# A change to a kernel

A Trainium2 kernel in raw Bass. Each change is traced through the code before it is run; then its result is given, and at the end why.

## The inputs

From the reference program:

~~~python
D_MODEL = 1024
BATCH = 1
SEQ = 128
DEPTH = 2
DEC_BATCH = 1
DEC_SEQ = 128
PAST_LEN = 128
GRID_W = 64
A_HEADS = 8
A_KV_HEADS = 2
A_HEAD_DIM = 64
A_WINDOW = 128
A_BLOCK = 128
ROPE_BASE = 10000.0
B_HEADS = 4
B_HEAD_DIM = 64
B_DECAY_RANK = 64
B_AAA_RANK = 64
B_GATE_RANK = 128
B_GN_EPS = 64e-5
C_HEADS = 4
C_KEY_DIM = 32
C_VAL_DIM = 64
C_GATE_RANK = 16
C_GATE_NORM = 16.0
C_CHUNK = 64
D_FF = 2816
N_EXPERTS = 8
TOP_K = 2
D_FF_EXPERT = 3584
LN_EPS = 1e-5
DN_ALPHA = (2.0 * DEPTH) ** 0.25
DN_BETA = (8.0 * DEPTH) ** -0.25
A_Q_W = A_HEADS * A_HEAD_DIM
A_KV_W = A_KV_HEADS * A_HEAD_DIM
B_W = B_HEADS * B_HEAD_DIM
C_K_W = C_HEADS * C_KEY_DIM
C_V_W = C_HEADS * C_VAL_DIM
IN_SPLITS = (A_Q_W, A_KV_W, A_KV_W, B_W, B_W, B_W, C_K_W, C_K_W, C_V_W, C_V_W, D_MODEL, D_MODEL, D_MODEL)
IN_W = sum(IN_SPLITS)
NEG_INF = -1e30
F32 = jnp.float32
kernel_name = "hybrid_prefix_swa_rwkv7_gla_diffusion_step"
~~~

The reference program's inputs, by name, type and shape:

~~~text
x_prompt: float32 [1, 128, 1024]
x_sample: float32 [1, 128, 1024]
cache_attn_k: float32 [1, 2, 128, 2, 64]
cache_attn_v: float32 [1, 2, 128, 2, 64]
state_rwkv: float32 [1, 2, 2, 4, 64, 64]
state_gla: float32 [1, 2, 2, 4, 32, 64]
c: float32 [1, 1024]
c_ctx: float32 [1024]
w_ada: float32 [2, 1024, 6144]
b_ada: float32 [2, 6144]
w_in: float32 [2, 1024, 5376]
attn_sink: float32 [2, 8]
rwkv_w0: float32 [2, 2, 256]
rwkv_w_a: float32 [2, 2, 1024, 64]
rwkv_w_b: float32 [2, 2, 64, 256]
rwkv_a0: float32 [2, 2, 256]
rwkv_a_a: float32 [2, 2, 1024, 64]
rwkv_a_b: float32 [2, 2, 64, 256]
rwkv_g_a: float32 [2, 1024, 128]
rwkv_g_b: float32 [2, 128, 256]
rwkv_k_k: float32 [2, 256]
rwkv_k_a: float32 [2, 256]
rwkv_r_k: float32 [2, 4, 64]
rwkv_ln_g: float32 [2, 256]
rwkv_ln_b: float32 [2, 256]
gla_gate_a: float32 [2, 2, 1024, 16]
gla_gate_b: float32 [2, 2, 16, 128]
gla_gate_bias: float32 [2, 2, 128]
gla_norm_g: float32 [2, 64]
w_up_a: float32 [2, 512, 1024]
w_up_b: float32 [2, 256, 1024]
w_up_c: float32 [2, 256, 1024]
w_out: float32 [2, 1024, 1024]
ln1_g: float32 [2, 1024]
ln1_b: float32 [2, 1024]
ln2_g: float32 [2, 1024]
ln2_b: float32 [2, 1024]
ffn_w_gate: float32 [1, 1024, 2816]
ffn_w_up: float32 [1, 1024, 2816]
ffn_w_down: float32 [1, 2816, 1024]
moe_router: float32 [1, 1024, 8]
moe_w_gate: float32 [1, 8, 1024, 3584]
moe_w_up: float32 [1, 8, 1024, 3584]
moe_w_down: float32 [1, 8, 3584, 1024]
~~~

## The kernel

This version passes the check below. Parts that the changes do not touch are left out, as marked.

~~~python
from contextlib import ExitStack
import numpy as np
import concourse.bass as bass
from concourse import mybir
ALU = mybir.AluOpType
ACT = mybir.ActivationFunctionType
AX = mybir.AxisListType
F32 = mybir.dt.float32
U32 = mybir.dt.uint32
I32 = mybir.dt.int32
P = 128
D = 1024
KC = D // P
TOK = 2 * P
L = 2
TW = 256
RING = 6
FF = 2816
FFE = 3584
NE = 8
DENSE_UNITS = FF // TW
EXPERT_UNITS = FFE // TW
# ... lines 23 to 37 left out
LN_EPS = 1e-5
# ... lines 39 to 41 left out
H = P // 2
HALVES = [slice(0, H), slice(H, P)]
# ... lines 44 to 47 left out
ADA_TILES = 6 * D // TW
ADA_FIRST = ADA_TILES // 3
EARLY = [f"ada{n}" for n in range(ADA_FIRST, ADA_TILES)]
# ... lines 51 to 57 stand in the diff
MIX_TILES = [len(m) for m in MIX]
MIX_BASE = [0, MIX_TILES[0], sum(MIX_TILES)]
CST = {}
MOE_TABLES = 664
def build_constants():
    t = np.arange(P)
    row, col = t[:, None], t[None, :]
    parts = []
    def add(name, a):
        CST[name] = (sum(x.shape[1] for x in parts), a.shape[1])
        parts.append(a.astype(np.float32))
# ... lines 69 to 76 left out
    first, second = row < 64, row >= 64
# ... lines 78 to 99 left out
    add("hm64", (t[:, None] // 64 == np.arange(2)[None]))
    add("hm32", (t[:, None] // 32 == np.arange(4)[None]))
    add("iota", np.broadcast_to(t, (P, P)))
    add("ln_eps", np.full((P, 1), LN_EPS))
# ... lines 104 to 109 stand in the diff
    ctx = ExitStack()
    with ctx:
        def sb(name, shape, dt=F32):
            return ctx.enter_context(nc.sbuf_tensor(name, shape, dt))
        used_names = {}
        def sem(name):
            if name not in used_names:
                used_names[name] = ctx.enter_context(nc.semaphore(name))
            return used_names[name]
# ... lines 119 to 126 left out
        hT = sb("hT", [P, KC, TOK])
# ... lines 128 to 140 left out
        glb = sb("glb", [32, 256])
        s0r = sb("s0r", [P, 4, 64])
        s0g = sb("s0g", [P, 2, 64])
        kcT = sb("kcT", [P, P])
        vc = sb("vc", [P, P])
        router = sb("router", [P, KC, NE])
# ... lines 147 to 153 stand in the diff
        passes_i = sb("passes_i", [P, OVER + 2], I32)
        fstate = sb("fstate", [P, 2, 2, P])
        gstate = rowbuf
        bank = [ctx.enter_context(nc.psum_tensor(f"bank{i}", [P, 512], F32)) for i in range(8)]
        def ada_rows(n):
            return bank[0][32 * (n % 4):32 * (n % 4) + 32, 0:TW]
        def C(name):
            a, n = CST[name]
            return cst[:, a:a + n]
        def shaped(v, shape):
            names = "abcdef"[:len(shape)]
            if len(shape) < 2:
                return v
            return v.rearrange(f"p ({' '.join(names)}) -> p {' '.join(names)}",
                               **{k: n for k, n in zip(names[:-1], shape[:-1])})
        def carver(area, size, start=0):
            at = [start]
            def cut(*shape):
                a, n = at[0], int(np.prod(shape))
                assert a + n <= size, (a, n, size)
                at[0] = a + n
                return shaped(area[:, a:a + n], shape)
            return cut
        def bk(i, *shape):
            return shaped(bank[i][:, 0:int(np.prod(shape))], shape)
        cut = carver(mixer, 8192)
# ... lines 180 to 186 left out
        cut = carver(wide, WIDE)
# ... lines 188 to 191 left out
        cut = carver(work, WORK)
# ... lines 193 to 196 left out
        cut = carver(wide, WIDE)
# ... lines 198 to 208 left out
        cut = carver(wide, WIDE, shared)
# ... lines 210 to 213 left out
        cut = carver(work, WORK)
# ... lines 215 to 218 left out
        oc, gsq = cut(512), cut(512)
        sg = carver(wide, WIDE)(2 * len(GATES) - 8, TOK)
# ... lines 221 to 230 stand in the diff
        late_sum += [wide[:, LATE_SLOTS * SLOT + 512 * t:LATE_SLOTS * SLOT + 512 * t + 512] for t in range(6)]
        late_sum += [work[:, 6400 + 512 * t:6912 + 512 * t] for t in range(4)]
        cut = carver(work, WORK)
        hid, sgt = [cut(2, TOK) for _ in range(2)], [cut(2, TOK) for _ in range(2)]
        moe_ring = area[:, 0:MOE_RING * SLOT].rearrange("p (s n) -> p s n", s=MOE_RING)
        accT = carver(area, RING * SLOT + WORK + WIDE, MOE_RING * SLOT)(KC, TOK)
        cut = carver(mixer, 8192)
        hN, xg, selT = cut(2, D), [cut(KC, P) for _ in range(4)], [cut(TOK) for _ in range(4)]
        sel, selg = [cut(2, P) for _ in range(2)], [cut(2, P) for _ in range(2)]
        cut = carver(hT[:, :, :].rearrange("p c n -> p (c n)"), KC * TOK)
        mhid, mhidT, msig = ([cut(TW) for _ in range(2)] for _ in range(3))
        cut = carver(cst, CST["spare"][0] + MOE_TABLES, CST["lv0T0"][0])
# ... lines 243 to 245 left out
        cut = carver(cst, CST["mask0"][0], CST["tri0"][0])
        lg, top8, idxf, gts, pick2, member, slotno = (cut(2, NE) for _ in range(7))
        gap, key, sorted_key, orderf, crowded = cut(2, 2), cut(NE), cut(NE), cut(NSP), cut(NSP)
        ranked, product, excess = cut(NE, NE), cut(2, NE, NE), cut(2, NSP)
        cut = carver(cst, CST["mask0"][0] + 4 * P, CST["mask0"][0] + P)
# ... lines 251 to 261 left out
        def slot2(s):
            return ring[:, s, :].rearrange("p (c n) -> p c n", c=2)
# ... lines 264 to 292 left out
            evac_at[name] = (EVAC[name], n[EVAC[name]])
        EV_ACT, EV_DVE = n["act"], n["dve"]
# ... lines 295 to 307 stand in the diff
            return len(PASSES[q]) == 1
        def unit_tiles(q, i, k):
# ... lines 310 to 329 left out
        def wait_used(eng, q, i, k):
            eng.wait_ge(sem("moe_used"), tile_at[unit_tiles(q, i, k)[-1]] + 1)
# ... lines 332 to 355 left out
        def over_passes(eng):
            eng.wait_ge(sem("passes_known"), 1)
            return eng.value_load(passes_i[0:1, 0:1], min_val=1, max_val=1 + OVER)
        @block.sync
        def _(sp):
# ... lines 361 to 382 left out
            def mixer_tiles(l):
                for i, name in enumerate(MIX[l]):
# ... lines 385 to 393 left out
                    else:
                        sp.wait_ge(sem("dense_gu_used" if s % 3 < 2 else "dense_d_used"),
                                   DENSE_UNITS if s < 3 else DENSE_UNITS - 1)
                    full = sem(f"full{s}")
                    if name in EARLY:
                        n = int(name[3:])
                        src = ins["ada"][n // ADA_TILES, n % ADA_TILES]
                    else:
                        src = weight_tile(l, name)
                    sp.dma_start(ring[:, s, :], src).then_inc(full, 16)
# ... lines 404 to 435 left out
            def moe_load(slot, expert, u, k, full):
                src = moe[:, k, bass.ds(expert * EXPERT_UNITS + u, 1)].rearrange("p u n -> p (u n)")
# ... lines 438 to 450 left out
                    sp.wait_ge(sem("ln_var"), 3)
# ... lines 452 to 488 left out
                            .then_inc(sem("kept"), 16)
# ... lines 490 to 492 left out
                                   gstate[32 * h:32 * h + 32, :, 64 * h:64 * h + 64]).then_inc(sem("kept"), 16)
                pool.wait_ge(sem("kept"), 160 * (l + 1))
        @block.tensor
        def _(pe):
# ... lines 497 to 517 left out
            def ada_turn(g):
# ... lines 519 to 522 left out
                cols = bank[1][:, c:c + 16].rearrange("p (k h s) -> p h k s", k=4, h=2)
# ... lines 524 to 527 left out
                last.then_inc(sem("ada_turned"), 1)
# ... lines 529 to 556 left out
                        pe.wait_ge(sem("mod_read"), 1)
                    if l == 0 and name == "gate0":
                        pe.wait_ge(sem("mod_read"), 2)
# ... lines 560 to 579 left out
            def attention_and_inputs(l):
                evacuated(pe, l, "kv")
                if l == 1:
                    pe.wait_ge(sem("mod_read"), 3)
# ... lines 584 to 600 left out
                for n in range(24):
                    src = pL[:, n // 2, P * (n % 2):P * (n % 2) + P] if n < 16 else pP[:, n - 16, :]
# ... lines 603 to 644 left out
            def rwkv_stream(l, st):
# ... lines 646 to 713 left out
                for d in range(2):
                    pe.wait_ge(sem(f"inv_T{d}"), k * LEVELS)
                    for c in range(2):
# ... lines 717 to 719 left out
                        for i in range(2):
                            h = 2 * c + i
                            for x in HALVES:
                                last = mm(bank[2 + d][x, 64 * h:64 * h + 64], AKQ[d][:, c, 0, i, x],
                                          Vn[:, st, 64 * h:64 * h + 64], start=(st == 0), stop=True,
                                          skip_group_check=True)
# ... lines 726 to 736 left out
                for d in range(2):
                    one, two = HALVES[d], HALVES[1 - d]
# ... lines 739 to 743 left out
                for d in range(2):
                    two = HALVES[1 - d]
# ... lines 746 to 751 left out
                for c in range(2):
                    out = bk(6, 2, P)[:, c, :]
                    if st == 1:
                        for d in range(2):
                            mm(out, s0c[:, 2 * d + c, :, :], KR[d][:, c, 1, :], start=(d == 0), stop=False,
                               skip_group_check=True)
# ... lines 758 to 784 left out
            def norm_and_gla(l):
# ... lines 786 to 808 left out
                for x in range(4):
                    for h in range(4):
                        rows = slice(32 * h, 32 * h + 32)
# ... lines 812 to 832 left out
                    last = mm(bk(4, 2, 256)[:, d, :], K2gn[:, d, :], cv[:, 0, :], start=True, stop=True)
                last.then_inc(sem("gs_done"), 1)
# ... lines 835 to 844 stand in the diff
                    if m in (1, 3, 5):
                        last.then_inc(sem("ln_f"), 1)
                return last
            def rows_outer(l, tiles, src, first_bank, ready=None):
                n = 0
                for name in tiles:
                    s, full = fills[(l, name)]
                    pe.wait_ge(sem(f"full{s}"), full)
                    if ready is not None:
                        pe.wait_ge(sem("merged_ready"), ready + n // 2 + 1)
                    if name == "out3":
                        last_rows(lambda m: bk(first_bank + m // 2, 2, TOK)[:, m % 2, :], slot2(s), src[:, n:n + 2, :]).then_inc(sem("tile_used"), 1)
# ... lines 857 to 864 left out
            def merge(l):
# ... lines 866 to 869 left out
                rows_outer(l, ["up_b"], obT, 4)
                pe.wait_ge(sem("up_read"), 2 * l + 1)
# ... lines 872 to 900 stand in the diff
                    acc(bk(2 * par, 2, TOK)[:, h, :], [(slot8(3 * par)[:, c, P * h:P * h + P], hT[:, c, :])
                                                       for c in range(KC)], h_from=h_from if h == 0 else None)
                    if between:
                        between()
                pe.wait_ge(sem(f"full{3 * par + 1}"), k * 16 + DENSE_FULL[3 * par + 1])
                for h in range(2):
                    last = acc(bk(2 * par + 1, 2, TOK)[:, h, :], [(slot8(3 * par + 1)[:, c, P * h:P * h + P], hT[:, c, :])
                                                                  for c in range(KC)])
# ... lines 909 to 946 stand in the diff
                k = DENSE_UNITS // 2
                gate_up(1, k)
                down(0, k, DENSE_UNITS - 2)
                pe.wait_ge(sem("dense_hid"), DENSE_UNITS - 2)
# ... lines 951 to 966 stand in the diff
                    if c % 2 == 0:
                        continue
                    for m in (c - 1, c):
                        for st in range(2):
                            last = nc.tensor.transpose(bk(4 + 2 * st + m // 4, 4, P)[:, m % 4, :],
                                                       hT[:, m, P * st:P * st + P], ident)
# ... lines 973 to 1042 left out
                def down_features(first_bank, par, tile, first, final):
                    for c in range(2):
                        for m in range(KC):
                            for half in range(2):
                                a = P * m + H * half
                                last = mm(bk(first_bank + m // 4, 4, P)[HALVES[half], m % 4, 0:LW],
                                          m2(tile)[:, c, a:a + H], mhid[par][:, P * c:P * c + LW],
                                          start=(first and c == 0 and m % 4 == 0), stop=(final and c == 1),
                                          skip_group_check=True)
# ... lines 1052 to 1088 left out
                def down(q, i):
                    u = unit_at[(q, i)]
                    if i == 0 and q >= 2:
                        pe.wait_ge(sem("moe_added"), added[(q - 2, "y")])
                    if is_wide(q):
                        pe.wait_ge(sem("moe_hid"), u + 1)
                    else:
                        pe.wait_ge(sem("moe_hidT"), narrow_at[(q, i)] + 1)
                    tiles = [wait_tile(t) for t in unit_tiles(q, i, 2)]
                    ends = i == 0, i == EXPERT_UNITS - 1
                    if q == BY_FEATURE:
                        down_features(YBANK[q], u % 2, tiles[0], *ends)
                    elif is_wide(q):
                        down_wide(YBANK[q], u % 2, tiles[0], *ends, places(q))
                    else:
                        down_narrow(YBANK[q], u % 2, tiles, *ends)
# ... lines 1105 to 1108 left out
                def between(m):
                    if m < 3:
                        if m == 0:
                            pe.wait_ge(sem("moe_sel"), 2)
                        for q, part, out in SOON[m]:
                            prepare_part(q, part, out)
                    if m == SUMMED:
                        pe.wait_ge(sem("moe_sums"), 1)
                        turn_sums(by_feature(ysb[YSB[BY_FEATURE]]), YBANK[BY_FEATURE]).then_inc(sem("moe_sums_turned"), 1)
                    for q, part in part_at(m):
                        pe.wait_ge(sem("moe_taken"), 3 * q + part)
                        if part == 0:
                            pe.wait_ge(sem("moe_added"), added_before(m))
                        prepare_part(q, part, 3)
                    for q, b in back_at(m):
                        pe.wait_ge(sem("moe_added"), added_before(m))
                        if b == 0:
                            pe.wait_ge(sem("moe_taken"), taken_before(m))
                        back(q, b, 3)
# ... lines 1128 to 1189 left out
        def _(act):
            af = nc.scalar.activation
            steps = [0]
            def chained(ins):
                steps[0] += 1
                ins.then_inc(sem("act_chain"), 1)
                act.wait_ge(sem("act_chain"), steps[0])
# ... lines 1197 to 1199 left out
            def ada_row(pair):
# ... lines 1201 to 1203 left out
                rows = slice(64 * (pair % 2), 64 * (pair % 2) + 64)
                af(rowbuf[rows, pair // 2 % 2, :], bank[0][rows, 0:TW], ACT.Copy).then_inc(sem("ada_row"), 1)
# ... lines 1206 to 1208 left out
            roots, sums = [0], [0]
            def square_root(buf):
                roots[0] += 1
                sums[0] += 1
                act.wait_ge(sem("root_in"), sums[0])
# ... lines 1214 to 1225 stand in the diff
                    for st in range(2):
                        cols = slice(P * st, P * st + P)
                        last = af(hT[:, m, cols], yLN[:, m, cols], ACT.Identity, bias=hgb[:, n, 1, m, st:st + 1],
# ... lines 1229 to 1232 left out
            def keep_x(n):
                l, half = n // 2, n % 2
                gb = lnp if n == 3 else lna
                for m in range(KC):
                    if m % 2 == 0:
                        act.wait_ge(sem("ln_normed"), 4 * n + m // 2 + 1)
# ... lines 1239 to 1244 left out
            def project(l, names):
                for name in names:
# ... lines 1247 to 1250 left out
                    done = sem("ev_act")
                    if name == "decay_rate":
                        af(tanhT, b[:, 0, :], ACT.Tanh)
                        af(aaT, b[:, 1, :], ACT.Copy).then_inc(done, 1)
                    elif name == "gate_gla":
                        af(sgaT[:], b[:, 0, :], ACT.Sigmoid)
                        af(glaT[:], b[0:32, 1, :], ACT.Copy).then_inc(done, 1)
                    elif name == "cog":
                        af(ogs[:], b, ACT.Sigmoid).then_inc(sem("sig_og"), 1)
                    elif name in GATES:
                        i = GATES.index(name)
                        af(gate_tile(l, i), b, ACT.Sigmoid).then_inc(done, 1)
                    else:
                        dst = {"bv": vT, "cv": cv}[name]
                        af(dst[:], b, ACT.Copy).then_inc(done, 1)
# ... lines 1266 to 1285 left out
            def rwkv(l):
# ... lines 1287 to 1290 left out
                for d in range(2):
                    for c in range(2):
                        af(aT[:, d, c, :], bk(4 + d, 2, TOK)[:, c, :], ACT.Sigmoid,
                           bias=rv[:, l, 2 * d + c:2 * d + c + 1])
                af(gT, bk(6, 2, TOK), ACT.Copy).then_inc(sem("rw_act"), 1)
                project(l, ["cv", "cog"])
                for st in range(2):
# ... lines 1298 to 1309 left out
                    for j in range(1, LEVELS + 1):
                        for d in range(2 if j > 1 else 0):
                            act.wait_ge(sem("inv_turned"), 2 * (LEVELS - 1) * (k - 1) + 2 * (j - 2) + d + 1)
                            af(TmT[d], bk(4 + 3 * d, 4, H), ACT.Copy).then_inc(sem("inv_TT"), 1)
                    for d in range(2):
                        act.wait_ge(sem("x_done"), 2 * (k - 1) + d + 1)
                        af(Xs[d], bank[2 + d][:, 0:256], ACT.Copy).then_inc(sem("xs_ready"), 1)
                    for d in range(2):
                        act.wait_ge(sem("u_done"), 2 * (k - 1) + d + 1)
                        af(nU[d], bank[4 + d][:, 0:256], ACT.Copy, scale=-1.0).then_inc(sem("nu_half"), 1)
                    if l == 0 and st == 1:
                        early_rows(1)
                    for d in range(2):
                        two = HALVES[1 - d]
                        act.wait_ge(sem(f"inv_TP{d}"), k * (LEVELS + 1))
                        af(nU[d][two], bank[4 + d][two, 0:256], ACT.Copy, scale=-1.0).then_inc(sem("nu_ready"), 1)
                    act.wait_ge(sem("y_done"), k)
                    af(yT[:, :, P * st:P * st + P], bk(6, 2, P), ACT.Copy).then_inc(sem("yT_ready"), 1)
                    if l == 0 and st == 0:
                        early_rows(1)
            def norm_and_gla(l):
                act.wait_ge(sem("gabs_ready"), l + 1)
                chained(af(glog, glog, ACT.Exp))
                af(glog, glog, ACT.Ln, bias=1.0).then_inc(sem("gln_ready"), 1)
# ... lines 1334 to 1342 left out
                square_root(gtm)
                project(l, gates[6:])
            def dense_sigmoid(e, r, u, par, first=False):
                act.wait_ge(sem("dense_gu_used"), u + 1)
# ... lines 1347 to 1352 stand in the diff
                    for st in range(2):
                        last = af(hN[:, st, 512 * half:512 * half + 512], bank[4 + 2 * st + half][:, :], ACT.Copy)
# ... lines 1355 to 1374 left out
                def between(m):
                    if m < 3:
                        for q, part, src in SOON[m]:
                            take_part(q, part, src)
                    for q, part in part_at(m):
                        take_part(q, part, 3)
                def static_passes():
                    sigmoid(*UNITS[0])
                    for m, (q, i) in enumerate(UNITS):
                        if not is_wide(q):
                            act.wait_ge(sem("moe_turned"), narrow_at[(q, i)] + 1)
                            af(mhidT[m % 2], bank[2][:, 0:TW], ACT.Copy).then_inc(sem("moe_hidT"), 1)
# ... lines 1387 to 1389 left out
                def looped_pass(j):
# ... lines 1391 to 1396 left out
                    af(selT[LOOP_XG], bank[3][:, 0:TOK], ACT.Copy).then_inc(sem("moe_loop_taken"), 1)
                    def sigmoid_of(i):
# ... lines 1399 to 1401 left out
                        af(msig[i % 2], bank[i % 2][:, 0:TW], ACT.Sigmoid).then_inc(sem("moe_loop_sig"), 1)
                    sigmoid_of(0)
                    for i in range(N):
                        act.wait_ge(sem("moe_loop_turned"), j * N + (i + 1))
                        af(mhidT[i % 2], bank[2][:, 0:TW], ACT.Copy).then_inc(sem("moe_loop_hidT"), 1)
# ... lines 1407 to 1411 left out
                with act.Fori(0, over_passes(act)) as j:
                    looped_pass(j)
            for l in range(L):
                attention(l)
                rwkv(l)
# ... lines 1417 to 1423 stand in the diff
        @block.vector
        def _(dve):
            v = nc.vector
            steps = [0]
            def chained(ins):
                steps[0] += 1
                ins.then_inc(sem("dve_chain"), 1)
                dve.wait_ge(sem("dve_chain"), steps[0])
            mul = lambda o, a, b: v.tensor_tensor(o, a, b, ALU.mult)
            add = lambda o, a, b: v.tensor_tensor(o, a, b, ALU.add)
            sub = lambda o, a, b: v.tensor_tensor(o, a, b, ALU.subtract)
# ... lines 1435 to 1437 left out
            def over(a, n, axis=1):
                x = a.unsqueeze(axis)
                shape = list(x.shape)
                shape[axis] = n
                return x.to_broadcast(shape)
            roots = [0]
            def finish_root(buf):
                roots[0] += 1
                dve.wait_ge(sem("root_out"), roots[0])
                chained(v.reciprocal(buf, buf))
            def inverse_root(buf, source, eps):
                v.tensor_scalar(buf, source, eps, None, ALU.add).then_inc(sem("root_in"), 1)
                finish_root(buf)
# ... lines 1451 to 1457 stand in the diff
            def take_modulations(l, c0, c1, source):
                chained(add(mod[:, l, c0:c1, :], shaped(source[:, 0:2 * (c1 - c0)], (c1 - c0, 2)),
                            over(bada[:, l, c0:c1], 2, 2)))
                for a in (8, 32):
                    if c0 <= a < c1:
# ... lines 1463 to 1469 stand in the diff
                        sh, sc = mod[:, 0, m, st:st + 1], mod[:, 0, 8 + m, st:st + 1]
                        last = scaled(hT[:, m, P * st:P * st + P], xT[:, m, P * st:P * st + P], sc, sh)
# ... lines 1472 to 1482 left out
            def project(l, names):
                for name in names:
# ... lines 1485 to 1490 left out
                    elif name == "kv":
                        if l > 0:
                            dve.wait_ge(sem("kept"), 160 * l)
# ... lines 1494 to 1505 left out
            def attention(l):
# ... lines 1507 to 1539 left out
                mul(pL, pL, over(den[:, 8:16], 256, 2)).then_inc(sem("probs_ready"), 1)
# ... lines 1541 to 1573 left out
            def rwkv_stream(l, st):
                k = 2 * l + st + 1
                cols = slice(P * st, P * st + P)
# ... lines 1577 to 1608 left out
                for j in range(1, LEVELS + 1):
                    n = (k - 1) * (LEVELS + 1) + j
                    for d in range(2):
                        dve.wait_ge(sem(f"inv_MT{d}"), n)
                        mul(Pm[d], bk(2 + 3 * d, 4, H), over(C(f"lv{j}"), 4)).then_inc(sem(f"inv_P{d}"), 1)
                    for d in range(2):
                        dve.wait_ge(sem(f"inv_TP{d}"), n)
                        T = Tm[d] if j < LEVELS else TmT[d]
                        sub(T, T, bk(3 + 3 * d, 4, H)).then_inc(sem(f"inv_T{d}"), 1)
# ... lines 1618 to 1625 left out
                for d in range(2):
                    two = HALVES[1 - d]
                    dve.wait_ge(sem(f"inv_MT{d}"), k * (LEVELS + 1))
                    v.tensor_copy(Ws[d][two], bk(6 + d, 4, H)[two]).then_inc(sem(f"inv_P{d}"), 1)
# ... lines 1630 to 1637 left out
            def norm_and_gla(l):
# ... lines 1639 to 1644 left out
                sub(glog, gtm, glog).then_inc(sem("gabs_ready"), 1)
                dve.wait_ge(sem("gn_sum"), 2 * l + 2)
                v.tensor_scalar(rtmp2, bk(3, 2, TOK), GN_EPS, None, ALU.add).then_inc(sem("root_in"), 1)
                dve.wait_ge(sem("gln_ready"), l + 1)
                sub(glog, gtm, glog).then_inc(sem("glog_ready"), 1)
# ... lines 1650 to 1658 left out
                for st in range(2):
                    for d in range(2):
                        x = 2 * st + d
                        cols = slice(P * st, P * st + P)
# ... lines 1663 to 1691 left out
            def merge(l):
                evacuated(dve, l, "gate11")
                for br, tile in enumerate(["up_a1", "up_b", "up_c"]):
# ... lines 1695 to 1697 left out
                    for b in range(4):
                        ps = bk((4 if br == 1 else 0) + b, 2, TOK)
                        last = mul((merged if br == 0 else mtmp)[:, 2 * b:2 * b + 2, :], ps, gate_tile(l, 4 * br + b))
                        if br == 2:
                            chained(last)
                            two = merged[:, 2 * b:2 * b + 2, :]
# ... lines 1704 to 1710 left out
            def layer_norm(n, last_norm=False):
# ... lines 1712 to 1716 left out
                for m in range(KC):
# ... lines 1718 to 1721 left out
                    elif m == 6 and not last_norm:
                        dve.wait_ge(sem("dense_d_used"), DENSE_UNITS)
                    for st in range(2):
                        cols = slice(P * st, P * st + P)
                        last = v.scalar_tensor_tensor(yLN[:, m, cols], f(m, cols),
                                                      mod[:, l, 24 * half + 16 + m, st:st + 1], xT[:, m, cols],
# ... lines 1728 to 1743 stand in the diff
                        cols = slice(P * st, P * st + P)
# ... lines 1745 to 1750 stand in the diff
                    dve.wait_ge(sem("dense_d_used"), u - 1)
                chained(mul(sgt[par], sgt[par], bk(2 * par, 2, TOK)))
                mul(hid[par], sgt[par], bk(2 * par + 1, 2, TOK)).then_inc(sem("dense_hid"), 1)
            def late_products(t):
                dve.wait_ge(sem(f"full{RING + t % LATE_SLOTS}"), 16 * (t // LATE_SLOTS + 1))
                w, total = late_w[t % LATE_SLOTS], shaped(late_sum[t], (2, TW))
# ... lines 1757 to 1759 left out
                            dve.wait_ge(sem("dve_chain"), steps[0] - 1)
# ... lines 1761 to 1766 left out
                            last.then_inc(sem("dve_chain"), 1)
# ... lines 1768 to 1770 left out
            def select_pass(q):
# ... lines 1772 to 1780 left out
                else:
# ... lines 1782 to 1785 left out
                    last = mul(halves[1], halves[0], gate.unsqueeze(3).to_broadcast([P, 2, 2, 64]))
                last.then_inc(sem("moe_sel"), 1)
            def by_rank(table, source):
                chained(mul(product, source.unsqueeze(2).to_broadcast([P, 2, NE, NE]),
                            ranked.unsqueeze(1).to_broadcast([P, 2, NE, NE])))
                chained(v.tensor_reduce(table, product, AX.X, ALU.add))
# ... lines 1792 to 1798 stand in the diff
                chained(last)
                for st in range(2):
                    last = v.max_index(idxu[:, st, :], top8[:, st, :], lg[:, st, :])
                sub(gap[:, 0, :], top8[:, :, 1], top8[:, :, 0]).then_inc(sem("gap_ready"), 1)
# ... lines 1803 to 1808 left out
                add(member, lg, pick2).then_inc(sem("member_ready"), 1)
# ... lines 1810 to 1863 left out
            def experts():
# ... lines 1865 to 1880 left out
                def add_part(q, b, src):
                    dve.wait_ge(sem("moe_back"), 4 * q + b + 1)
                    two = accT[:, 2 * b:2 * b + 2, :]
                    last = v.tensor_copy(two, bk(src, 2, TOK)) if q == 0 else add(two, two, bk(src, 2, TOK))
                    last.then_inc(sem("moe_added"), 1)
                def between(m):
                    if m == 2:
                        spilled()
                    for q in CHOSEN:
                        if CHOSEN[q] == m:
                            select_pass(q)
                    if m == SUMMED:
                        wait_used(dve, BY_FEATURE, EXPERT_UNITS - 1, 2)
                        take_sums(by_feature(ysb[YSB[BY_FEATURE]]), YBANK[BY_FEATURE]).then_inc(sem("moe_sums"), 1)
                    for q in TAKEN:
                        if TAKEN[q] == m:
                            if q == BY_FEATURE:
                                dve.wait_ge(sem("moe_sums_turned"), 1)
                            take_pass(q)
                    for q, b in back_at(m):
                        add_part(q, b, 3)
                def looped_pass(j):
# ... lines 1903 to 1909 left out
                    for i in range(N):
                        par = i % 2
                        dve.wait_ge(sem("moe_loop_sig"), j * N + (i + 1))
                        mul(msig[par], msig[par], bank[par][:, 0:TW]).then_inc(sem("moe_loop_step"), 1)
                        dve.wait_ge(sem("moe_loop_step"), j * (N + 1) + (i + 2))
                        mul(mhid[par], msig[par], bank[par][:, TW:2 * TW]).then_inc(sem("moe_loop_hid"), 1)
                    dve.wait_ge(sem("moe_used"), j * N_LOOP + (N_TILES + N_LOOP))
                    take_y(ysb[LOOP_YSB], LOOP_YBANK).then_inc(sem("moe_loop_added"), 1)
                    for b in range(4):
                        dve.wait_ge(sem("moe_loop_back"), j * 4 + (b + 1))
                        two = accT[:, 2 * b:2 * b + 2, :]
                        add(two, two, bk(BACK_BANKS[b], 2, TOK)).then_inc(sem("moe_loop_added"), 1)
# ... lines 1922 to 1931 left out
            for l in range(L):
# ... lines 1933 to 1936 left out
                rwkv_inputs(l)
                for st in range(2):
                    rwkv_stream(l, st)
# ... lines 1940 to 1946 stand in the diff
                merge(l)
                layer_norm(2 * l)
                if l == 0:
                    for t in LATE_START:
                        late_products(t)
                    for u in range(DENSE_UNITS):
                        dense_hidden(0, u, u, u % 2, u < 2)
# ... lines 1954 to 1965 stand in the diff
                    experts()
                    layer_norm(3, last_norm=True)
def lay_out(x):
# ... lines 1969 to 1979 left out
    rows = [chunks(x["rwkv_a0"]).reshape(P, L, 4)]
# ... lines 1981 to 2027 left out
    rows = row_tiles(np.concatenate([up_a, x["w_up_b"], x["w_up_c"], x["w_out"]], 1))
# ... lines 2029 to 2035 left out
def kernel(**inputs):
# ... lines 2037 to 2041 left out
    ins = {n: nc.dram_tensor(f"in_{n}", a.shape, mybir.dt.from_np(a.dtype), kind="ExternalInput").ap()
# ... lines 2043 to 2051 left out
~~~

## The check

Each version is built for the chip and then run in the instruction-level simulator with its race detector on. The run must end, and the outputs must be finite and agree with the reference within bounds. A version can fail by a data race, a semaphore race, a deadlock, NaN or inf, wrong values, a read of memory that it has not written, or a refusal by the build. The simulator fills memory that was never written with NaN and refuses most reads of bytes that still belong to an earlier tile. The race detector takes semaphore waits and drains, with what follows from them, as order. Queue order serves between TensorE's matmuls and transposes, except in the row-tile case below; on another engine it does not order a compute instruction's write after an earlier compute instruction's read, whatever the distance. It also counts as data races, when nothing orders them, two engines on one PSUM bank and 32-partition quadrant, reads included; two matmuls from different row tiles of one tiling mode into one bank and quadrant; and two Pool instructions in which different Q7 cores both read or both write the same 16 partitions, the cores being counted from each operand's start partition. A wait on an engine's compute instruction covers its earlier compute instructions. Most reads of SBUF or PSUM bytes last written under another tensor's name are refused, padding included.

## Change 1, to the kernel above

~~~diff
--- before.py
+++ after.py
@@ -51,7 +51,7 @@
 LATE_SLOTS = 3
 LATE_START = [0, 1]
 LATE_OF_UNIT = [[t for t in range(3 * u + 2, 3 * u + 5) if t < ADA_TILES] for u in range(DENSE_UNITS)]
-LATE_FIRST, LATE_MID = 8, 16
+LATE_GROUPS = ADA_TILES // 4
 MIX = [FIRST + EARLY * (l == 0) + GATES + ["up_a0", "up_a1", "up_b", "up_c"] + [f"out{i}" for i in range(4)]
        for l in range(L)]
 WEIGHTS = FIRST + GATES + ["up_a0", "up_a1", "up_b", "up_c"] + [f"out{i}" for i in range(4)]
@@ -104,6 +104,7 @@
     add("iota8", np.broadcast_to(np.arange(8), (P, 8)))
     add("order8", np.broadcast_to(np.arange(8) - 8.0 * NE * TOK * (np.arange(8) == FIXED), (P, 8)))
     add("sooner", np.broadcast_to((np.arange(NSP)[None, :] < np.arange(NSP)[:, None]).reshape(-1), (P, NSP * NSP)))
+    add("lead4", t[:, None] == 32 * np.arange(4)[None])
     return np.concatenate(parts, 1)
 NCST = build_constants().shape[1]
 def build_program(nc, ins, outs):
@@ -147,7 +148,7 @@
         kT = sb("kT", [P, TOK])
         av = sb("av", [P, 2, P])
         rowbuf = sb("rowbuf", [P, 2, TW])
-        zeros = sb("zeros", [P, 512])
+        picks = sb("picks", [P, 512])
         table_in = sb("table_in", [P, 1])
         idxu = sb("idxu", [P, 3, 8], U32)
         order_i = sb("order_i", [P, NE], I32)
@@ -221,10 +222,12 @@
         early_gates = [kfT[:, :, :], decay_rate[:, :, :], shaped(wbB[:, :], (2, TOK)), shaped(abB[:, :], (2, TOK))]
         def gate_tile(l, i):
             if l == 1 and i == 4:
-                return shaped(zeros[:, :], (2, TOK))
+                return shaped(picks[:, :], (2, TOK))
             return early_gates[i] if i < 4 else sg[:, 2 * i - 8:2 * i - 6, :]
         cut = carver(work, WORK)
-        merged, mtmp, yLN, rstd = cut(KC, TOK), cut(KC, TOK), cut(KC, TOK), cut(TOK)
+        merged, mtmp, yLN = cut(KC, TOK), cut(KC, TOK), cut(KC, TOK)
+        lnmean, lnvar, msq = cut(H), cut(H), cut(H)
+        MEAN_BANK = [5, 5, 0, 5]
         cut = carver(wide, WIDE)
         late_w = [cut(KC, TW) for _ in range(LATE_SLOTS)]
         late_sum = [mixer[:, 512 * t:512 * t + 512] for t in range(14)]
@@ -295,13 +298,6 @@
         def evacuated(eng, l, name):
             who, k = evac_at[name]
             eng.wait_ge(sem(f"ev_{who}"), (EV_ACT if who == "act" else EV_DVE) * l + k)
-        def dense_loop(eng, unit):
-            for par in range(2):
-                unit(0, par, par, par, True)
-            with eng.Fori(1, DENSE_UNITS // 2) as i:
-                for par in range(2):
-                    unit(0, i * 2 + par, i * 2 + par, par)
-            unit(0, DENSE_UNITS - 1, DENSE_UNITS - 1, 0)
         def places(q):
             return CAP[PASSES[q][0]] if len(PASSES[q]) == 1 else P
         def is_wide(q):
@@ -835,10 +831,8 @@
                 pe.wait_ge(sem("gsq_ready"), l + 1)
                 mm(bank[5][:, :], C("blkm"), gsq, start=True, stop=True).then_inc(sem("gms_done"), 1)
                 next_gates(6 if l == 0 else 1)
-            def last_rows(out, weights, x, between=None):
+            def last_rows(out, weights, x):
                 for m in range(KC):
-                    if between:
-                        between()
                     for c in range(2):
                         last = mm(out(m), weights[:, c, P * m:P * m + P], x[:, c, :],
                                   start=False, stop=(c == 1), skip_group_check=True)
@@ -872,29 +866,51 @@
                 rows_outer(l, ["up_c"], ocT, 0)
                 pe.wait_ge(sem("up_read"), 2 * l + 2)
                 rows_outer(l, [f"out{i}" for i in range(4)], merged, 4, ready=4 * l)
-            def late_rows(t0, t1):
-                for t in range(t0, t1):
+            def late_rows(g):
+                for t in range(4 * g, 4 * g + 4):
                     pe.wait_ge(sem("late_used"), t + 1)
-                    cols = bank[3 if t < LATE_FIRST else 2][:, 4 * t:4 * t + 4].rearrange("p (h s) -> p h s", h=2)
+                    rows, total = slice(32 * (t % 4), 32 * (t % 4) + 32), shaped(late_sum[t], (2, TW))
                     for st in range(2):
-                        for h in range(2):
-                            for x in range(2):
-                                a = 256 * st + P * h + H * x
-                                last = mm(cols[HALVES[x], h, st:st + 1], late_sum[t][:, a:a + H], C("ones")[:, 0:1],
-                                          start=True, stop=True)
-                    if t + 1 in (LATE_FIRST, ADA_TILES):
-                        last.then_inc(sem("ada_turned"), 1)
+                        last = mm(bank[2][rows, 0:TW], picks[:, 32 * st:32 * st + 32], total[:, st, :],
+                                  start=(st == 0), stop=(st == 1))
+                last.then_inc(sem("late_sum"), 1)
+            def late_turn(g):
+                pe.wait_ge(sem("late_row"), g + 1)
+                cols = bank[3][:, 16 * g:16 * g + 16].rearrange("p (k h s) -> p h k s", k=4, h=2)
+                for h in range(2):
+                    for x in range(2):
+                        a = P * h + H * x
+                        last = mm(cols[HALVES[x], h], rowbuf[:, g % 2, a:a + H], C("rows8"), start=True, stop=True)
+                if g == LATE_GROUPS - 1:
+                    last.then_inc(sem("ada_turned"), 1)
             def layer_norm(n):
-                for b, src, ready, done in ((0, yLN, "ln_y", "ln_mean"), (1, mtmp, "ln_sq", "ln_var")):
-                    if n == 1 and b == 1:
-                        late_rows(LATE_MID, LATE_MID + 1)
-                    for m in range(KC):
-                        if m % 2 == 0:
-                            pe.wait_ge(sem(ready), 4 * n + m // 2 + 1)
-                        last = mm(bank[b][:, 0:TOK], C("mean_d"), src[:, m, :], start=(m == 0), stop=(m == KC - 1))
-                    last.then_inc(sem(done), 1)
-                if n == 1:
-                    late_rows(LATE_MID + 1, ADA_TILES)
+                def strips(out, src, m):
+                    for g in range(4):
+                        a = 32 * g
+                        last = mm(out[a:a + 32], C("mean_d")[:, a:a + 32], src[:, m, 2 * a:2 * a + H],
+                                  start=(m == 0), stop=(m == KC - 1), skip_group_check=True)
+                    return last
+                def spread(out, rows):
+                    for g in range(4):
+                        last = mm(out[:, H * g:H * g + H], C("lead4")[:, g:g + 1].to_broadcast([P, P]), rows,
+                                  start=True, stop=True)
+                    last.then_inc(sem("ln_spread"), 1)
+                for c in range(5):
+                    if c < 4:
+                        pe.wait_ge(sem("ln_y"), 4 * n + c + 1)
+                        for m in (2 * c, 2 * c + 1):
+                            last = strips(bank[0][:, TOK:TOK + H], yLN, m)
+                        if c == 3:
+                            last.then_inc(sem("ln_mean"), 1)
+                    if c > 0:
+                        pe.wait_ge(sem("ln_sq"), 4 * n + c)
+                        for m in (2 * c - 2, 2 * c - 1):
+                            last = strips(bank[1][:, 0:H], mtmp, m)
+                last.then_inc(sem("ln_var"), 1)
+                pe.wait_ge(sem("ln_mean_in"), n + 1)
+                spread(bank[MEAN_BANK[n]], lnmean)
+                pe.wait_ge(sem("ln_rstd"), n + 1)
+                spread(bank[1][:, TOK:2 * TOK], lnvar)
             def gate_up(par, k, h_from=None, between=None):
                 pe.wait_ge(sem(f"full{3 * par}"), k * 16 + DENSE_FULL[3 * par])
                 for h in range(2):
@@ -909,38 +925,39 @@
                     if between and h == 0:
                         between()
                 last.then_inc(sem("dense_gu_used"), 1)
-            def down(par, k, hid_count, final=False, between=None):
+            def down(par, k, hid_count, first=False, final=False, between=None):
                 pe.wait_ge(sem(f"full{3 * par + 2}"), k * 16 + DENSE_FULL[3 * par + 2])
                 pe.wait_ge(sem("dense_hid"), hid_count)
                 if final:
-                    last_rows(lambda m: bk(4 + m // 2, 2, TOK)[:, m % 2, :], slot2(3 * par + 2), hid[par],
-                              between).then_inc(sem("dense_d_used"), 1)
+                    last_rows(lambda m: bk(4 + m // 2, 2, TOK)[:, m % 2, :], slot2(3 * par + 2),
+                              hid[par]).then_inc(sem("dense_d_used"), 1)
                     return
                 for c in range(2):
                     for m in range(KC):
                         last = mm(bk(4 + m // 2, 2, TOK)[:, m % 2, :], slot2(3 * par + 2)[:, c, P * m:P * m + P],
-                                  hid[par][:, c, :], start=False, stop=False, skip_group_check=True)
+                                  hid[par][:, c, :], start=(first and c == 0 and m % 2 == 0), stop=False,
+                                  skip_group_check=True)
                         if between and m % 3 == 2:
                             between()
                 last.then_inc(sem("dense_d_used"), 1)
             def dense_mixer():
-                pe.wait_ge(sem("ln_y"), 4)
-                for b in range(4):
-                    mm(bank[4 + b][:, :], zeros[:, 0:P], zeros[:, :], start=True, stop=False,
-                       skip_group_check=True)
                 gate_up(0, 1, h_from=4)
                 def turn(i):
                     for par in (1, 0):
                         if par == 0 or not isinstance(i, int):
                             pe.wait_ge(sem("dense_hid"), i * 2 + (0 if par else 1))
                         gate_up(par, i + (1 if par else 2))
-                        down(1 - par, i + 1, i * 2 + (1 if par else 2))
+                        down(1 - par, i + 1, i * 2 + (1 if par else 2), first=(par == 1 and isinstance(i, int)))
                 done = [0]
                 def next_late():
-                    if done[0] == 0:
+                    g = done[0]
+                    done[0] += 1
+                    if g == 0:
                         pe.wait_ge(sem("dense_hid"), DENSE_UNITS - 1)
-                    late_rows(done[0], done[0] + 1)
-                    done[0] += 1
+                    if 0 < g <= LATE_GROUPS:
+                        late_turn(g - 1)
+                    if g < LATE_GROUPS:
+                        late_rows(g)
                 turn(0)
                 with pe.Fori(1, DENSE_UNITS // 2 - 1) as i:
                     turn(i)
@@ -951,16 +968,15 @@
                 gate_up(0, k + 1, between=next_late)
                 next_late()
                 down(1, k, DENSE_UNITS - 1, between=next_late)
-                assert done[0] == LATE_FIRST
-                down(0, k + 1, DENSE_UNITS, final=True, between=next_late)
-                assert done[0] == LATE_MID
+                assert done[0] > LATE_GROUPS
+                down(0, k + 1, DENSE_UNITS, final=True)
             def expert_mixer():
                 for c in range(KC):
                     pe.wait_ge(sem("h_ready" if c % 2 == 0 else "h_act"), (12 if c % 2 == 0 else 8) + c // 2 + 1)
                     for st in range(2):
                         for x in range(2):
                             a = P * st + H * x
-                            last = mm(bank[st][HALVES[x], 0:NE], hT[:, c, a:a + H], router[:, c, :],
+                            last = mm(bank[2 + st][HALVES[x], 0:NE], hT[:, c, a:a + H], router[:, c, :],
                                       start=(c == 0), stop=(c == KC - 1))
                     if c == KC - 1:
                         last.then_inc(sem("logits_done"), 1)
@@ -1214,12 +1230,10 @@
                 af(buf, buf, ACT.Sqrt).then_inc(sem("root_out"), 1)
             def layer_norm(n):
                 for c in range(4):
-                    act.wait_ge(sem("ln_centered"), 4 * n + c + 1)
+                    act.wait_ge(sem("ln_y"), 4 * n + c + 1)
                     af(mtmp[:, 2 * c:2 * c + 2, :], yLN[:, 2 * c:2 * c + 2, :], ACT.Square).then_inc(sem("ln_sq"), 1)
                 af(table_in[:], C("ln_eps"), ACT.Sqrt)
-                act.wait_ge(sem("ln_var"), n + 1)
-                roots[0] += 1
-                af(rstd, bank[1][:, 0:TOK], ACT.Sqrt, bias=C("ln_eps")).then_inc(sem("root_out"), 1)
+                square_root(lnvar)
                 for c in range(4 if n < 3 else 0):
                     m = 2 * c + 1
                     act.wait_ge(sem("ln_normed"), 4 * n + c + 1)
@@ -1347,6 +1361,11 @@
                 if not first:
                     act.wait_ge(sem("dense_hid"), u - 1)
                 af(sgt[par], bk(2 * par, 2, TOK), ACT.Sigmoid).then_inc(sem("dense_sig"), 1)
+            def late_row(g):
+                if g == 0:
+                    act.wait_ge(sem("kept"), 160)
+                act.wait_ge(sem("late_sum"), g + 1)
+                af(rowbuf[:, g % 2, :], bank[2][:, 0:TW], ACT.Copy).then_inc(sem("late_row"), 1)
             def experts():
                 for half in range(2):
                     act.wait_ge(sem("hN_done"), half + 1)
@@ -1417,7 +1436,16 @@
                 norm_and_gla(l)
                 layer_norm(2 * l)
                 if l == 0:
-                    dense_loop(act, dense_sigmoid)
+                    for u in range(2):
+                        dense_sigmoid(0, u, u, u, True)
+                    with act.Fori(1, DENSE_UNITS // 2) as i:
+                        for par in range(2):
+                            dense_sigmoid(0, i * 2 + par, i * 2 + par, par)
+                    for g in range(3):
+                        late_row(g)
+                    dense_sigmoid(0, DENSE_UNITS - 1, DENSE_UNITS - 1, 0)
+                    for g in range(3, LATE_GROUPS):
+                        late_row(g)
                 else:
                     experts()
                 layer_norm(2 * l + 1)
@@ -1451,7 +1479,7 @@
             v.memset(cS[:], 0.0).then_inc(sem("silu_c"), 1)
             dve.wait_ge(sem("sig_c"), 1)
             mul(cS[:, :, 0:2], cS[:, :, 0:2], cT[:]).then_inc(sem("silu_c"), 1)
-            v.memset(zeros[:], 0.0)
+            v.memset(picks[:, 0:64], 0.0)
             dve.wait_ge(sem("params_in"), 4 * 16)
             for l in range(L):
                 v.tensor_scalar(omk[:, l, :], rv[:, l, 6:8], -1.0, 1.0, ALU.mult, ALU.add)
@@ -1463,7 +1491,7 @@
                         chained(v.tensor_scalar(mod[:, l, a:a + 8, :], mod[:, l, a:a + 8, :], 1.0, None, ALU.add))
             dve.wait_ge(sem("ada_turned"), ADA_FIRST // 4)
             take_modulations(0, 0, 16, bank[1])
-            v.memset(zeros[:, 0:1], 0.0).then_inc(sem("mod_read"), 1)
+            v.memset(picks[:, 0:1], 1.0).then_inc(sem("mod_read"), 1)
             def modulate_input():
                 for m in range(KC):
                     for st in range(2):
@@ -1728,16 +1756,15 @@
                                                       ALU.mult, ALU.add)
                     if m % 2 == 1:
                         last.then_inc(sem("ln_y"), 1)
-                dve.wait_ge(sem("ln_mean"), n + 1)
-                for c in range(4):
+                def center(c):
                     two = yLN[:, 2 * c:2 * c + 2, :]
-                    sub(two, two, over(bank[0][:, 0:TOK], 2)).then_inc(sem("ln_centered"), 1)
-                finish_root(rstd)
-                for c in range(4):
+                    sub(two, two, over(bank[MEAN_BANK[n]][:, 0:TOK], 2)).then_inc(sem("ln_centered"), 1)
+                def normalize(c):
+                    dve.wait_ge(sem("ln_centered"), 4 * n + c + 1)
                     two = yLN[:, 2 * c:2 * c + 2, :]
-                    mul(two, two, over(rstd, 2)).then_inc(sem("ln_normed"), 1)
+                    mul(two, two, over(bank[1][:, TOK:2 * TOK], 2)).then_inc(sem("ln_normed"), 1)
                     if last_norm:
-                        continue
+                        return
                     dve.wait_ge(sem("ln_normed"), 4 * n + c + 1)
                     m = 2 * c
                     for st in range(2):
@@ -1745,6 +1772,23 @@
                         last = scaled(hT[:, m, cols], yLN[:, m, cols], hgb[:, n, 0, m, st:st + 1],
                                       hgb[:, n, 1, m, st:st + 1])
                     last.then_inc(sem("h_ready"), 1)
+                dve.wait_ge(sem("ln_mean"), n + 1)
+                v.tensor_copy(lnmean, bank[0][:, TOK:TOK + H]).then_inc(sem("ln_mean_in"), 1)
+                dve.wait_ge(sem("ln_mean_in"), n + 1)
+                chained(mul(msq, lnmean, lnmean))
+                dve.wait_ge(sem("ln_var"), n + 1)
+                chained(sub(lnvar, bank[1][:, 0:H], msq))
+                v.tensor_scalar(lnvar, lnvar, 0.0, LN_EPS, ALU.max, ALU.add).then_inc(sem("root_in"), 1)
+                dve.wait_ge(sem("ln_spread"), 2 * n + 1)
+                center(0)
+                roots[0] += 1
+                dve.wait_ge(sem("root_out"), roots[0])
+                v.reciprocal(lnvar, lnvar).then_inc(sem("ln_rstd"), 1)
+                for c in range(1, 4):
+                    center(c)
+                dve.wait_ge(sem("ln_spread"), 2 * n + 2)
+                for c in range(4):
+                    normalize(c)
             def dense_hidden(e, r, u, par, first=False):
                 dve.wait_ge(sem("dense_sig"), u + 1)
                 if not first:
@@ -1792,7 +1836,7 @@
             def route():
                 dve.wait_ge(sem("logits_done"), 1)
                 for st in range(2):
-                    last = v.tensor_copy(lg[:, st, :], bank[st][:, 0:NE])
+                    last = v.tensor_copy(lg[:, st, :], bank[2 + st][:, 0:NE])
                 chained(last)
                 for st in range(2):
                     last = v.max(top8[:, st, :], lg[:, st, :])
@@ -1940,7 +1984,7 @@
                 if l == 0:
                     dve.wait_ge(sem("ada_turned"), ADA_TILES // 4)
                     take_modulations(0, 16, 48, bank[1])
-                    v.memset(zeros[:, 0:1], 0.0).then_inc(sem("mod_read"), 1)
+                    v.memset(picks[:, 33:34], 1.0).then_inc(sem("mod_read"), 1)
                     chained(v.tensor_scalar(lna[:], lnp[:], ALPHA, None, ALU.mult))
                     fuse_modulations(0)
                 norm_and_gla(l)
@@ -1954,12 +1998,10 @@
                         for t in LATE_OF_UNIT[u]:
                             late_products(t)
                     dve.wait_ge(sem("ada_turned"), ADA_TILES // 4 + 1)
-                    take_modulations(1, 0, 16, bank[3])
+                    take_modulations(1, 0, 48, bank[3])
+                    v.memset(table_in[:], 0.0).then_inc(sem("mod_read"), 1)
                     fuse_modulations(1)
                     layer_norm(1)
-                    dve.wait_ge(sem("ada_turned"), ADA_TILES // 4 + 2)
-                    take_modulations(1, 16, 48, bank[2][:, 32:])
-                    v.memset(table_in[:], 0.0).then_inc(sem("mod_read"), 1)
                     fuse_modulations(2)
                 else:
                     route()
~~~

### Trace

1. Hunks in order.
   - LATE_GROUPS = 24//4 = 6 replaces LATE_FIRST and LATE_MID.
   - Constant `lead4` (4 columns) is added at the end of cst.
   - `zeros` becomes `picks`, also gate tile (1,4).
   - In work, rstd goes; lnmean, lnvar, msq (64 columns each) and MEAN_BANK arrive.
   - dense_loop goes; last_rows loses `between`.
   - late_rows sums into bank 2; late_turn writes bank 3. PE layer_norm uses strips in banks 0 and 1, then spreads.
   - down gets `first`, and the zero matmuls with `wait ln_y 4` go. next_late is reworked; logits move to banks 2 and 3.
   - ACT squares on ln_y, roots lnvar and runs late_row into rowbuf.
   - DVE gets picks memsets, a new norm sequence, logits reads from banks 2/3, and one take_modulations(1,0,48).

2. Names and space. work: merged, mtmp, yLN fill 0..6144; lnmean, lnvar, msq fill 6144..6336. The late sums start at 6400, so there is no overlap; rstd formerly reached 6400. cst grows by 16 bytes per partition.

3. picks. `memset(picks[:, 0:64], 0.0)`, then column 0 := 1, later column 33 := 1. The slice 0:32 is hot in its column 0 and the slice 32:64 in its column 1. So output row 0 of a strip is state 0 and row 1 is state 1. The memsets are separated by chained waits inside take_modulations. PE reads after `late_used`, a DVE increment issued later than all three memsets. Columns 64..511 stay unwritten until ACT fills the whole tile as gate (1,4), before merge(1) reads it.

4. late_rows(g). For g=0, t=0..3, each t writes bank[2][32k:32k+32, 0:256] from two matmuls, start at st 0 and stop at st 1. Each k is its own quadrant, so a start clears only its own strip. All have K=128, so one row tile. lhsT has 32 columns and the output starts at 32k, a legal column tile.

5. late_turn. Column 16g+4k+2h+s equals 4t+2h+s, chunk 2t+h, state s. Six groups fill columns 0..95, which `take_modulations(1, 0, 48, bank[3])` reshapes to (48,2); 8 and 32 both lie in range for the +1. `rows8` and its definition stand in left-out lines.

6. next_late count. gate_up calls between for h=0,1, then once for h=0: 3. One bare call: 4. down calls at m=2,5 for two c: 8. `g == 0` waits dense_hid 10, so unit 9's reads of banks 2 and 3 by ACT and DVE are over. g=6 does late_turn(5), g=7 nothing, and `done[0] > 6` holds.

7. Can group g overwrite bank 2 while ACT reads g-1? late_turn(g-1) waits late_row g, which is that read, and comes before late_rows(g). rowbuf[g%2] is rewritten after late_sum g+1, and PE's late_turn(g-2) lies before that increment. rowbuf is also gstate: `act.wait_ge(sem("kept"), 160)` covers the first layer's ten state DMAs, and layer 1's come after pool's own wait at 160.

8. Deadlock over ACT's order? ACT does units 0..9, late_row 0..2, unit 10, late_row 3..5. PE issues late_sum 1,2,3 inside gate_up(0,6), before dense_gu_used 11. late_turn(2) comes after it. DVE's late products end with t=23 in unit 7, so late_used reaches 24 without unit 10. No cycle.

9. down with first. turn(0) is an int call: par=1 gives down(0,1,1,first=True). At c=0, even m starts and clears the bank; odd m finds clear bits and overwrites; c=1 adds, as the Trainium skill says of first_mm on the first matmul of a bank. The removed ln_y wait guarded DVE's reads of banks 4..7; `dense_hid` 1 now follows them on DVE, and also the center reads of bank 5.

10. Strips. Group g reads src columns 64g..64g+63 into partitions 32g..32g+31, mean in bank 0 columns 256..319, squares in bank 1 columns 0..63. Spread's lhsT is 1 at row 32g only, so out[:, 64g:64g+64] is row 32g on all partitions, 256 columns in order. A stationary step of 0 lies within the range stated for weight loads.

11. Norm order. ACT squares chunk c after ln_y 4n+c+1, and DVE centers in place only after ln_var, which needs ln_sq 4n+4 and all strips. So neither Square nor PE sees centered data. Var = E[x²]−mean², clamped at 0, plus eps; then sqrt, reciprocal, ln_rstd. root_in gets one increment per LN, matching ACT's one square_root; root_out matches DVE's roots. Finite and accurate in fp32.

12. PSUM conflicts in the norm. DVE copies bank 0 while PE writes bank 1. For n=2 the mean spreads to bank 0 only after ln_mean_in. The rstd spread into bank 1 waits ln_rstd, after DVE's read of bank 1. Bank 5 for n=0,1 is spread after ln_mean_in, hence after every f read of banks 4..7.

13. New long read: normalize reads bank 1 while PE may already work on early chunks. After n=0, gate_up(0) streams into bank 0, and bank 1 only after chunk 3's h_ready. After n=2, logits go to banks 2 and 3, which explains the move. After n=1, the first projection of layer 1 stands in left-out lines; a bank 1 accumulation fed chunk by chunk would collide, but no printed line shows one.

14. Banks 2 and 3 with route. DVE copies logits after logits_done; PE's printed next writes are transposes in banks 4..7, and prepare_part waits moe_sel. PE lines in between are left out.

15. table_in. DVE's memset now precedes LN 1. ACT's Sqrt write there follows ln_y, issued by DVE later; ACT's older writes are covered by ada_turned 7 through late_row. mod_read's third increment still comes after both modulation reads.

16. ln_var 3 still means PE has read mtmp for n=2, so SP's wait remains true for it. Slots over yLN and the old rstd needed a later guard before; the new small buffers die before normalize ends. Those guards are left out.

17. No fault appears on the printed lines. The riskiest new access is DVE's read of bank 1 during normalize beside PE; for the dense layer it closes with the h_from waits before `bank[2 * par + 1]`, and for experts with `bank[2 + st]`. Remaining doubt rests on the left-out projection and route lines. The forecast is a pass.

Verdict before the run: it passes the check (chance of passing: 80 in 100).

### Result

The version passed the check. It also gave the right result on a Trainium2 chip.

## Why change 1 passed

A near version failed with a data race:

~~~text
PsumBankConflict: PSUM bank conflict (core 0): DVE READ(bank3) and the earlier PE WRITE(bank3) both use PSUM bank 3, partitions 0-31, and nothing orders them: the earlier instruction is PE instruction #2150 and engine DVE is only synchronized with PE instructions through #2147.
Prior Instruction I-4876 :  PE Matmult out=[dt.float32@bank3_set+34:[[512, 64], [4, 4], [1, 2]]] in=[dt.float32@cst_set:[[4483, 128], [1, 8]], dt.float32@rowbuf_set+128:[[512, 128], [1, 64]]] start_tensor_calc=True stop_tensor_calc=True tile_size=(128, 64) tile_position=(0, 0) 
[cut]
~~~

From that version to this one:

~~~diff
--- before.py
+++ after.py
@@ -882,5 +882,5 @@
                         a = P * h + H * x
                         last = mm(cols[HALVES[x], h], rowbuf[:, g % 2, a:a + H], C("rows8"), start=True, stop=True)
-                if g in (1, LATE_GROUPS - 1):
+                if g == LATE_GROUPS - 1:
                     last.then_inc(sem("ada_turned"), 1)
             def layer_norm(n):
@@ -1999,10 +1999,8 @@
                             late_products(t)
                     dve.wait_ge(sem("ada_turned"), ADA_TILES // 4 + 1)
-                    take_modulations(1, 0, 16, bank[3])
+                    take_modulations(1, 0, 48, bank[3])
+                    v.memset(table_in[:], 0.0).then_inc(sem("mod_read"), 1)
                     fuse_modulations(1)
                     layer_norm(1)
-                    dve.wait_ge(sem("ada_turned"), ADA_TILES // 4 + 2)
-                    take_modulations(1, 16, 48, bank[3][:, 32:])
-                    v.memset(table_in[:], 0.0).then_inc(sem("mod_read"), 1)
                     fuse_modulations(2)
                 else:
~~~

The easiest place to break is bank 3, which PE fills in six groups (`ADA_TILES // 4` = 6) and DVE then reads. `ada_turned` stands at 6 once layer 0 is served. `if g == LATE_GROUPS - 1:` gives the seventh increment only on the last matmul of group 5, and DVE waits for `ADA_TILES // 4 + 1` = 7. The single `take_modulations(1, 0, 48, bank[3])` therefore reads columns 0 to 95 after every `late_turn` write.

The near version also incremented at g = 1. Its wait for 7 was met after group 1, and `take_modulations(1, 0, 16, bank[3])` read columns 0 to 31 while PE went on. The message's matmul writes from column 34, that is 16*2 + 2: group 2, h = 1. Its `rowbuf_set+128` is buffer 0, a = 128, x = 0. The columns are disjoint from those read, but the bank and partitions 0-31 are the same.

That is the deciding rule, from the message and the Trainium skill's PSUM page: two engines on one bank and quadrant need an order whatever the addresses. That page records wrong data and error 1004 for such collisions. The message names only a DVE read of bank 3; in the printed DVE code of the near version this call is the only one that reads that bank between unit 9 and the wait for `ADA_TILES // 4 + 2`. The near version on a chip: not run. This version gave the right result there.

The trace in hindsight. The forecast was right. No step that the verdict rests on was found false; step 15 speaks of both modulation reads where a single `take_modulations(1, 0, 48, bank[3])` is left, and the step range in step 10 is stated for fast weight load, which excludes fp32. The real risk was closed only in pieces: step 5 placed all six groups in columns 0 to 95, step 6 put `late_turn(5)` in the call with g = 6, and step 15 used `ada_turned` 7. No step asked whether DVE might read bank 3 between groups, and the last step named bank 1 as the riskiest access.

Recounted and sound: 3 + 1 + 4 = 8 calls, t = 23 in unit 7, and 6144 to 6336 for the small buffers.

Steps 13, 14 and 16 rested in part on left-out lines: the first projection after norm 1, the PE lines around the route, the slot guards. Step 5 left `rows8` open. The pass and the chip run settle these doubts for this version.

To carry over. When matmuls fill one PSUM bank and quadrant in several groups, check that the semaphore value another engine waits for can only come from the last group's final matmul or a later one, or that PE waits for that engine's read before its next write there; without either, an increment after a part lets it read the bank during later writes, even at other columns.
